# RMS-norm gains moved to feature-major columns applied after the transpose, with lead times, small DMAs and one copy reassigned

A Trainium2 kernel in Tile, reviewed for correctness before it was run.

## The reference

~~~python
import jax, jax.numpy as jnp
from jax import lax
import numpy as np
D_MODEL = 1024
BATCH = 1
SEQ = 256
DEPTH = 2
HEAD_DIM = 64
N_HEADS = D_MODEL // HEAD_DIM
D_MIX = N_HEADS * HEAD_DIM
H_A = N_HEADS // 2
H_B = N_HEADS - H_A
H_C = N_HEADS // 2
H_D = N_HEADS - H_C
D_FF = 256 * ((8 * D_MODEL + 3 * 256 - 1) // (3 * 256))
FFN_RES_WEIGHT = 0.5
Q_BLOCK = 128
MOBA_BLOCK = 256
MOBA_TOPK = 3
MOBA_Q_BLOCK = 64
DILATED_BRANCHES = ((128, 1), (512, 4), (2048, 16))
ROPE_THETA = 10000.0
RMS_EPS = 1e-6
N_EVEN = (DEPTH + 1) // 2
N_ODD = DEPTH // 2
kernel_name = 'hybrid_sb_moba_fox_dilated_macaron'
def rms_norm(x, g):
    xf = x.astype(jnp.float32)
    y = xf * lax.rsqrt(jnp.mean(xf * xf, axis=-1, keepdims=True) + RMS_EPS)
    return (y * g.astype(jnp.float32)).astype(x.dtype)
def swiglu(x, w_gate, w_up, w_down):
    return (jax.nn.silu(x @ w_gate) * (x @ w_up)) @ w_down
def rope_tables(seq):
    inv = 1.0 / (ROPE_THETA ** (jnp.arange(0, HEAD_DIM, 2, dtype=jnp.float32) / HEAD_DIM))
    ang = jnp.arange(seq, dtype=jnp.float32)[:, None] * inv[None, :]
    return jnp.cos(ang), jnp.sin(ang)
def apply_rope(x, cos, sin):
    x1, x2 = jnp.split(x, 2, axis=-1)
    c = cos.astype(x.dtype)
    s = sin.astype(x.dtype)
    return jnp.concatenate([x1 * c - x2 * s, x2 * c + x1 * s], axis=-1)
def split_heads(t, n_heads):
    b, s, _ = t.shape
    return t.reshape(b, s, n_heads, HEAD_DIM).transpose(0, 2, 1, 3)
def merge_heads(t):
    b, h, s, d = t.shape
    return t.transpose(0, 2, 1, 3).reshape(b, s, h * d)
def to_query_blocks(t, blk):
    b, h, s = t.shape[:3]
    t = t.reshape(b, h, s // blk, blk, *t.shape[3:])
    return jnp.moveaxis(t, 2, 0)
def from_query_blocks(t):
    n, b, h, blk, d = t.shape
    return jnp.moveaxis(t, 0, 2).reshape(b, h, n * blk, d)
def stick_breaking_attention(q, k, v):
    b, h, s, dh = q.shape
    scale = dh ** -0.5
    kpos = jnp.arange(s)
    def one_block(args):
        q_blk, i = args
        qpos = i * Q_BLOCK + jnp.arange(Q_BLOCK)
        strict = kpos[None, :] < qpos[:, None]
        z = jnp.einsum('bhqd,bhkd->bhqk', q_blk, k).astype(jnp.float32) * scale
        log_keep = jnp.where(strict, jax.nn.log_sigmoid(-z), 0.0)
        suffix = lax.cumsum(log_keep, axis=3, reverse=True)
        between = jnp.concatenate([suffix[..., 1:], jnp.zeros_like(suffix[..., :1])], axis=-1)
        weight = jnp.where(strict, jnp.exp(jax.nn.log_sigmoid(z) + between), 0.0)
        return jnp.einsum('bhqk,bhkd->bhqd', weight.astype(v.dtype), v)
    out = lax.map(one_block, (to_query_blocks(q, Q_BLOCK), jnp.arange(s // Q_BLOCK)))
    return from_query_blocks(out)
def moba_attention(q, k, v):
    b, h, s, dh = q.shape
    scale = dh ** -0.5
    n_kb = -(-s // MOBA_BLOCK)
    pad = n_kb * MOBA_BLOCK - s
    k_pad = jnp.pad(k, ((0, 0), (0, 0), (0, pad), (0, 0)))
    v_pad = jnp.pad(v, ((0, 0), (0, 0), (0, pad), (0, 0)))
    k_blocks = k_pad.reshape(b, h, n_kb, MOBA_BLOCK, dh)
    v_blocks = v_pad.reshape(b, h, n_kb, MOBA_BLOCK, dh)
    k_mean = jnp.mean(k_blocks.astype(jnp.float32), axis=3)
    top_k = min(MOBA_TOPK, n_kb)
    bi = jnp.arange(b)[:, None, None, None]
    hi = jnp.arange(h)[None, :, None, None]
    blk_ids = jnp.arange(n_kb)
    local = jnp.arange(MOBA_BLOCK)
    n_sel = top_k * MOBA_BLOCK
    def one_block(args):
        q_blk, i = args
        q0 = i * MOBA_Q_BLOCK
        qpos = q0 + jnp.arange(MOBA_Q_BLOCK)
        own = q0 // MOBA_BLOCK
        gate = jnp.einsum('bhqd,bhnd->bhqn', q_blk.astype(jnp.float32), k_mean)
        gate = jnp.where(blk_ids < own, gate, -jnp.inf)
        _, sel = lax.top_k(gate, top_k)
        sel_ok = jnp.arange(top_k) < own
        k_sel = k_blocks[bi, hi, sel]
        v_sel = v_blocks[bi, hi, sel]
        s_sel = jnp.einsum('bhqd,bhqnkd->bhqnk', q_blk, k_sel).astype(jnp.float32) * scale
        s_sel = jnp.where(sel_ok[:, None], s_sel, -jnp.inf).reshape(b, h, MOBA_Q_BLOCK, n_sel)
        k_own = lax.dynamic_slice_in_dim(k_pad, own * MOBA_BLOCK, MOBA_BLOCK, axis=2)
        v_own = lax.dynamic_slice_in_dim(v_pad, own * MOBA_BLOCK, MOBA_BLOCK, axis=2)
        s_own = jnp.einsum('bhqd,bhkd->bhqk', q_blk, k_own).astype(jnp.float32) * scale
        s_own = jnp.where(own * MOBA_BLOCK + local[None, :] <= qpos[:, None], s_own, -jnp.inf)
        p = jax.nn.softmax(jnp.concatenate([s_sel, s_own], axis=-1), axis=-1).astype(v.dtype)
        p_sel = p[..., :n_sel].reshape(b, h, MOBA_Q_BLOCK, top_k, MOBA_BLOCK)
        p_own = p[..., n_sel:]
        return (jnp.einsum('bhqnk,bhqnkd->bhqd', p_sel, v_sel)
                + jnp.einsum('bhqk,bhkd->bhqd', p_own, v_own))
    out = lax.map(one_block, (to_query_blocks(q, MOBA_Q_BLOCK), jnp.arange(s // MOBA_Q_BLOCK)))
    return from_query_blocks(out)
def forgetting_attention(q, k, v, log_f):
    b, h, s, dh = q.shape
    scale = dh ** -0.5
    c = jnp.cumsum(log_f, axis=-1)
    kpos = jnp.arange(s)
    def one_block(args):
        q_blk, c_blk, i = args
        qpos = i * Q_BLOCK + jnp.arange(Q_BLOCK)
        logits = (jnp.einsum('bhqd,bhkd->bhqk', q_blk, k).astype(jnp.float32) * scale
                  + c_blk[..., :, None] - c[..., None, :])
        logits = jnp.where(kpos[None, :] <= qpos[:, None], logits, -jnp.inf)
        p = jax.nn.softmax(logits, axis=-1).astype(v.dtype)
        return jnp.einsum('bhqk,bhkd->bhqd', p, v)
    out = lax.map(one_block, (to_query_blocks(q, Q_BLOCK), to_query_blocks(c, Q_BLOCK),
                              jnp.arange(s // Q_BLOCK)))
    return from_query_blocks(out)
def dilated_window_attention(q, k, v):
    b, h, s, dh = q.shape
    scale = dh ** -0.5
    def one_block(args):
        q_blk, i = args
        qpos = i * Q_BLOCK + jnp.arange(Q_BLOCK)
        maxes, denoms, outs = [], [], []
        for window, dil in DILATED_BRANCHES:
            steps = jnp.arange(window // dil + 1)
            kpos = qpos[:, None] - dil * steps[None, :]
            idx = jnp.maximum(kpos, 0)
            k_g = jnp.take(k, idx, axis=2)
            v_g = jnp.take(v, idx, axis=2)
            logits = jnp.einsum('bhqd,bhqnd->bhqn', q_blk, k_g).astype(jnp.float32) * scale
            logits = jnp.where(kpos >= 0, logits, -jnp.inf)
            m = jnp.max(logits, axis=-1, keepdims=True)
            e = jnp.exp(logits - m)
            l = jnp.sum(e, axis=-1, keepdims=True)
            outs.append(jnp.einsum('bhqn,bhqnd->bhqd', e, v_g.astype(jnp.float32)) / l)
            maxes.append(m)
            denoms.append(l)
        m_all = jnp.stack(maxes)
        s_all = jnp.stack(denoms) * jnp.exp(m_all - jnp.max(m_all, axis=0, keepdims=True))
        alpha = s_all / jnp.sum(s_all, axis=0, keepdims=True)
        return jnp.sum(alpha * jnp.stack(outs), axis=0).astype(v.dtype)
    out = lax.map(one_block, (to_query_blocks(q, Q_BLOCK), jnp.arange(s // Q_BLOCK)))
    return from_query_blocks(out)
def mix_stick_moba(xn, w_in, g_q_b, g_k_b, cos, sin):
    q, k, v = jnp.split(xn @ w_in, 3, axis=-1)
    q, k, v = split_heads(q, N_HEADS), split_heads(k, N_HEADS), split_heads(v, N_HEADS)
    out_a = stick_breaking_attention(q[:, :H_A], k[:, :H_A], v[:, :H_A])
    q_b = apply_rope(rms_norm(q[:, H_A:], g_q_b), cos, sin)
    k_b = apply_rope(rms_norm(k[:, H_A:], g_k_b), cos, sin)
    out_b = moba_attention(q_b, k_b, v[:, H_A:])
    return merge_heads(jnp.concatenate([out_a.astype(xn.dtype), out_b.astype(xn.dtype)], axis=1))
def mix_forget_dilated(xn, w_in, b_f, g_q_c, g_k_c, g_q_d, g_k_d, cos, sin):
    proj = xn @ w_in
    q, k, v = jnp.split(proj[..., :3 * D_MIX], 3, axis=-1)
    q, k, v = split_heads(q, N_HEADS), split_heads(k, N_HEADS), split_heads(v, N_HEADS)
    log_f = jax.nn.log_sigmoid((proj[..., 3 * D_MIX:] + b_f).astype(jnp.float32)).transpose(0, 2, 1)
    q_c = rms_norm(q[:, :H_C], g_q_c)
    k_c = rms_norm(k[:, :H_C], g_k_c)
    out_c = forgetting_attention(q_c, k_c, v[:, :H_C], log_f)
    q_d = apply_rope(rms_norm(q[:, H_C:], g_q_d), cos, sin)
    k_d = apply_rope(rms_norm(k[:, H_C:], g_k_d), cos, sin)
    out_d = dilated_window_attention(q_d, k_d, v[:, H_C:])
    return merge_heads(jnp.concatenate([out_c.astype(xn.dtype), out_d.astype(xn.dtype)], axis=1))
def setup_inputs(seed: int = 0) -> dict:
    key = jax.random.key(seed)
    ks = jax.random.split(key, 20)
    def normal(k, shape, scale):
        return jax.random.normal(k, shape, jnp.float32) * scale
    def gain(k, shape):
        return 1.0 + 0.02 * jax.random.normal(k, shape, jnp.float32)
    return {
        'x': normal(ks[0], (BATCH, SEQ, D_MODEL), 1.0),
        'norm_ffn1': gain(ks[1], (DEPTH, D_MODEL)),
        'ffn1_w_gate': normal(ks[2], (DEPTH, D_MODEL, D_FF), D_MODEL ** -0.5),
        'ffn1_w_up': normal(ks[3], (DEPTH, D_MODEL, D_FF), D_MODEL ** -0.5),
        'ffn1_w_down': normal(ks[4], (DEPTH, D_FF, D_MODEL), D_FF ** -0.5),
        'norm_mix': gain(ks[5], (DEPTH, D_MODEL)),
        'w_in_ab': normal(ks[6], (N_EVEN, D_MODEL, 3 * D_MIX), D_MODEL ** -0.5),
        'g_q_b': gain(ks[7], (N_EVEN, HEAD_DIM)),
        'g_k_b': gain(ks[8], (N_EVEN, HEAD_DIM)),
        'w_in_cd': normal(ks[9], (N_ODD, D_MODEL, 3 * D_MIX + H_C), D_MODEL ** -0.5),
        'b_f': normal(ks[10], (N_ODD, H_C), 0.1),
        'g_q_c': gain(ks[11], (N_ODD, HEAD_DIM)),
        'g_k_c': gain(ks[12], (N_ODD, HEAD_DIM)),
        'g_q_d': gain(ks[13], (N_ODD, HEAD_DIM)),
        'g_k_d': gain(ks[14], (N_ODD, HEAD_DIM)),
        'w_out': normal(ks[15], (DEPTH, D_MIX, D_MODEL), D_MIX ** -0.5),
        'norm_ffn2': gain(ks[16], (DEPTH, D_MODEL)),
        'ffn2_w_gate': normal(ks[17], (DEPTH, D_MODEL, D_FF), D_MODEL ** -0.5),
        'ffn2_w_up': normal(ks[18], (DEPTH, D_MODEL, D_FF), D_MODEL ** -0.5),
        'ffn2_w_down': normal(ks[19], (DEPTH, D_FF, D_MODEL), D_FF ** -0.5),
    }
def reference(x, norm_ffn1, ffn1_w_gate, ffn1_w_up, ffn1_w_down, norm_mix, w_in_ab, g_q_b, g_k_b,
              w_in_cd, b_f, g_q_c, g_k_c, g_q_d, g_k_d, w_out, norm_ffn2, ffn2_w_gate, ffn2_w_up,
              ffn2_w_down):
    cos, sin = rope_tables(x.shape[1])
    for layer in range(DEPTH):
        j = layer // 2
        x = x + FFN_RES_WEIGHT * swiglu(rms_norm(x, norm_ffn1[layer]), ffn1_w_gate[layer],
                                        ffn1_w_up[layer], ffn1_w_down[layer])
        xn = rms_norm(x, norm_mix[layer])
        if layer % 2 == 0:
            mixed = mix_stick_moba(xn, w_in_ab[j], g_q_b[j], g_k_b[j], cos, sin)
        else:
            mixed = mix_forget_dilated(xn, w_in_cd[j], b_f[j], g_q_c[j], g_k_c[j],
                                       g_q_d[j], g_k_d[j], cos, sin)
        x = x + mixed @ w_out[layer]
        x = x + FFN_RES_WEIGHT * swiglu(rms_norm(x, norm_ffn2[layer]), ffn2_w_gate[layer],
                                        ffn2_w_up[layer], ffn2_w_down[layer])
    return x
_drawn_inputs = setup_inputs
def setup_inputs(seed=0):
    import zlib
    import numpy as np
    out = dict(_drawn_inputs(seed))
    spreads = {}
    factors = {'norm_ffn1': 4.433,
     'norm_mix': 3.46,
     'g_q_b': 8.0,
     'g_k_b': 8.0,
     'b_f': 6.388,
     'g_q_c': 21.405,
     'g_k_c': 22.801,
     'g_q_d': 8.0,
     'g_k_d': 8.0,
     'norm_ffn2': 5.673}
    for name, (base, spread) in spreads.items():
        noise = np.random.default_rng([zlib.crc32(name.encode()), seed]).standard_normal(out[name].shape)
        drawn = base * np.exp(spread * noise) if base else spread * noise
        out[name] = __import__('jax').numpy.asarray(drawn.astype(out[name].dtype))
    for name, factor in factors.items():
        out[name] = (out[name] * factor).astype(out[name].dtype)
    return out
~~~

## The kernel before

This version passed the check below.

~~~python
import numpy as np
from contextlib import ExitStack
import concourse.bass as bass
import concourse.tile as tile
from concourse import mybir
from concourse._compat import with_exitstack
F32 = mybir.dt.float32
F32R = mybir.dt.float32r
BF = mybir.dt.bfloat16
AF = mybir.ActivationFunctionType
ALU = mybir.AluOpType
AX = mybir.AxisListType
PE = mybir.EngineType.PE
P = 128
TAIL = 3
LEAD_R, LEAD_N, LEAD_F, OVER = 14.0, 10.0, 8.0, 4
LEAD_X = ((1.7, 1.7), (1.7, 3.0))
LEAD_0 = 3.0
PACE = ((6.0, 6.0), (6.0, 6.0))
HP = P // 2
D = 1024
KT = D // P
DFF = 2816
FT = DFF // P
SEQ = 256
HD = 64
EPS = 1e-6
NEG = -3.0e38
_CONST_COLS = {}
def _host_consts():
    r = np.arange(P)
    row, col = r[:, None], r[None, :]
    parts = {}
    parts["ident"] = np.eye(P)
    d_off = P + row - col
    d_dia = row - col
    def weight(d):
        w = (d <= 128) * 1.0 + (d % 4 == 0) + (d % 16 == 0)
        return np.where(d >= 0, w, 0.0)
    one = np.ones((P, P))
    parts["neg_d"] = np.where(weight(d_off) == 0, NEG, 0.0)
    parts["neg_q"] = np.where(col > row, NEG, 0.0)
    parts["neg_t"] = np.where(row >= col, NEG, 0.0)
    parts["le"] = np.where(row <= col, 1.0, 0.0)
    parts["w_dil"] = np.concatenate([weight(d_dia), weight(d_off), weight(d_dia)], axis=1)
    parts["suf"] = np.where(row > col, -1.0, 0.0)
    parts["nones"] = -one
    inv = np.float32(1.0) / (np.float32(10000.0) ** (np.arange(0, HD, 2, dtype=np.float32) / np.float32(HD)))
    ang = np.arange(SEQ, dtype=np.float32)[:, None] * inv[None, :]
    c, s = np.cos(ang), np.sin(ang)
    cc = np.concatenate([c, c], axis=1).reshape(2, P, HD).transpose(1, 0, 2).reshape(P, 2 * HD)
    ss = np.concatenate([-s, s], axis=1).reshape(2, P, HD).transpose(1, 0, 2).reshape(P, 2 * HD)
    parts["cc"] = cc
    parts["ss"] = ss
    o = 0
    for n, a in parts.items():
        _CONST_COLS[n] = (o, a.shape[1])
        o += a.shape[1]
    return np.concatenate([a.astype(np.float32) for a in parts.values()], axis=1)
_CONSTS = _host_consts()
def bcast_rows(ap, offset, n):
    return bass.AP(tensor=ap.tensor, offset=ap.offset + offset, ap=[[0, P], [1, n]])
class Weave:
    def __init__(self):
        self.t = 0.0
        self.tasks = []
    def spawn(self, gen, delay=0.0):
        task = [self.t + delay, gen, False]
        self.tasks.append(task)
        return task
    def _run(self, task):
        try:
            task[0] = self.t + next(task[1])
        except StopIteration:
            task[2] = True
            self.tasks.remove(task)
    def poll(self):
        while self.tasks:
            task = min(self.tasks, key=lambda k: k[0])
            if task[0] > self.t:
                return
            self._run(task)
    def join(self, *tasks):
        while not all(k[2] for k in tasks):
            task = min(self.tasks, key=lambda k: k[0])
            self.t = max(self.t, task[0])
            self._run(task)
@with_exitstack
def trunk(ctx, tc, a, out):
    nc = tc.nc
    const = ctx.enter_context(tc.tile_pool(name="const", bufs=1))
    keep = ctx.enter_context(tc.tile_pool(name="keep", bufs=1))
    raw_p = ctx.enter_context(tc.tile_pool(name="raw", bufs=3))
    spl_p = ctx.enter_context(tc.tile_pool(name="spl", bufs=9))
    gain_p = ctx.enter_context(tc.tile_pool(name="gain", bufs=1))
    xpool = ctx.enter_context(tc.tile_pool(name="xp", bufs=1))
    small = ctx.enter_context(tc.tile_pool(name="small", bufs=4))
    hgp = ctx.enter_context(tc.tile_pool(name="hg", bufs=1))
    psum = ctx.enter_context(tc.tile_pool(name="psum", bufs=2, space=bass.MemoryType.PSUM))
    ctx.enter_context(tc.manual_schedule(engines={PE}))
    pe = Weave()
    seen = {}
    def nm(s):
        seen[s] = seen.get(s, 0) + 1
        return f"{s}_{seen[s]}"
    def bank(tag, bufs):
        return psum.tile([P, 512], F32, tag=tag, bufs=bufs, name=nm(tag))
    def acc():
        return bank("acc", 3)
    def obank():
        return bank("o", 1)
    def zbank():
        return bank("z", 2)
    def pair():
        return psum.tile([P, 2, 512], F32, tag="tt", bufs=1, name=nm("tt"))
    def mm(o, lhsT, rhs, start, stop=True, at_once=1):
        n = int(np.prod(rhs.shape[1:]))
        nc.tensor.matmul(o, lhsT, rhs, start=start, stop=stop, skip_group_check=True)
        pe.t += max(0.107, n * (4 if rhs.dtype == F32 else 1) / 2400) / at_once
    def mm3(ps, xh, xl, wh, wl, first, last):
        mm(ps, xh, wh, first, False)
        mm(ps, xh, wl, False, False)
        mm(ps, xl, wh, False, last)
    def transposes(*srcs):
        tb, n, vs = pair(), 0, []
        for src in srcs:
            n0 = n
            for j in range(src.shape[-1] // P):
                for b in range(2):
                    r = slice(b * HP, (b + 1) * HP)
                    nc.tensor.transpose(tb[:, b, n * HP:(n + 1) * HP], src[r, j * P:(j + 1) * P], ident[r, r])
                n += 1
                pe.t += 0.065
            vs.append(tb[:, :, n0 * HP:n * HP].rearrange("p b (c t) -> p c b t", t=HP))
        return vs
    def halves(v):
        return v.rearrange("p c (b t) -> p c b t", t=HP)
    x = [keep.tile([P, D], F32, name=f"x{t}") for t in range(2)]
    ident = const.tile([P, P], F32, name="ident")
    ones = const.tile([P, P], F32, name="ones")
    mhalf = const.tile([P, 16], F32, name="mhalf")
    nc.gpsimd.memset(ones, 1.0)
    nc.gpsimd.memset(mhalf, -0.5)
    def load_x(t):
        nc.sync.dma_start(x[t], a["x"][0, t * P:(t + 1) * P, :])
    def load_gain(src, layer, queue=nc.scalar):
        g = gain_p.tile([P, D], F32, tag="gain", name=nm("gain"))
        queue.dma_start(g, bcast_rows(src, layer * D, D))
        return g
    identb = const.tile([P, P], BF, name="identb")
    negb = const.tile([P, 3, P], BF, name="negb")
    late = {}
    def load_consts():
        c0 = _CONST_COLS["le"][0]
        cst = const.tile([P, _CONSTS.shape[1] - c0], F32, name="cst")
        nc.sync.dma_start(cst, a["consts"][:, c0:])
        tmp = raw_p.tile([P, c0 - P], F32, tag="raw", name="tmp")
        nc.sync.dma_start(tmp, a["consts"][:, P:c0])
        nc.gpsimd.tensor_copy(identb, ident)
        nc.gpsimd.tensor_copy(negb.rearrange("p a b -> p (a b)"), tmp[:, 0:3 * P])
        late["cst"] = cst, c0
    def cv(n):
        o, w = _CONST_COLS[n]
        cst, c0 = late["cst"]
        return cst[:, o - c0:o - c0 + w]
    def rpow(ss, n, width):
        m = small.tile([P, width], F32, tag=f"ms{width}", bufs=2, name=nm("ms"))
        nc.vector.tensor_scalar(m, ss, 1.0 / n, EPS, op0=ALU.mult, op1=ALU.add)
        r = small.tile([P, width], F32, tag=f"rp{width}", bufs=2, name=nm("rp"))
        nc.gpsimd.tensor_tensor(r, m, mhalf[:, :width], op=ALU.pow)
        return r
    first_units = []
    def unit(src, shape):
        w = raw_p.tile([P, *shape], F32, tag="raw", name=nm("raw"))
        n = shape[0] // 2
        if first_units:
            for i in range(2):
                nc.sync.dma_start(w[:, i * n:(i + 1) * n], src[:, i * n:(i + 1) * n])
            first_units.pop()()
        else:
            nc.sync.dma_start(w, src)
        parts = []
        for i in range(2):
            wi = w[:, i * n:(i + 1) * n]
            hi = spl_p.tile([P, n, shape[1]], F32R, tag="hi", name=nm("hi"))
            lo = spl_p.tile([P, n, shape[1]], F32R, tag="lo", name=nm("lo"))
            nc.scalar.copy(hi, wi)
            nc.vector.tensor_sub(lo, wi, hi.bitcast(F32))
            parts.append((hi, lo))
        return lambda k: tuple(v[:, k % n] for v in parts[k // n])
    def col_units(src, c0, width):
        per = 4 if width > 256 else 8
        us = [unit(src[k0 * P:(k0 + per) * P, c0:c0 + width].rearrange("(k p) n -> p k n", p=P), [per, width])
              for k0 in range(0, KT, per)]
        return lambda k: us[k // per](k % per)
    def split_evac(v, hi, lo):
        nc.scalar.copy(halves(hi), v)
        nc.vector.tensor_sub(halves(lo), v, halves(hi).bitcast(F32))
    def residual(ps, t, h, scale):
        sl = slice(h * 512, (h + 1) * 512)
        nc.vector.scalar_tensor_tensor(x[t][:, sl], ps, scale, x[t][:, sl], op0=ALU.mult, op1=ALU.add)
    class Normed:
        def __init__(self, g, wide=False):
            self.hi, self.lo = [xpool.tile([P, KT, SEQ], F32R, tag=f"xt{i}", name=nm("xt")) for i in range(2)]
            self.rb = xpool.tile([P, SEQ], F32, tag="rb", name=nm("rb")) if wide else None
            self.g, self.r, self.ready, self.rdone, self.xg = g, [None, None], [[], []], [None, None], [[], []]
        def start(self, t, h, ps, scale):
            self.ready[t].append(pe.spawn(self.transpose(t, h, ps, scale, LEAD_X[t][h])))
        def transpose(self, t, h, ps, scale, lead):
            tk, sl, kk = slice(t * P, (t + 1) * P), slice(h * 512, (h + 1) * 512), slice(4 * h, 4 * h + 4)
            residual(ps, t, h, scale)
            xg = xpool.tile([P, 512], F32, tag="xg", bufs=2, name=nm("xg"))
            nc.vector.tensor_mul(xg, x[t][:, sl], self.g[:, sl])
            self.xg[t].append(xg)
            yield lead
            split_evac(*transposes(xg), self.hi[:, kk, tk], self.lo[:, kk, tk])
            if h == 1:
                self.rdone[t] = pe.spawn(self.inverse(t, self.xg[t]))
        def both(self, t, gains, lead):
            self.ready[t].append(pe.spawn(self.transpose_both(t, gains, lead)))
        def transpose_both(self, t, gains, lead):
            for h in range(2):
                xg = xpool.tile([P, 512], F32, tag="xg", bufs=2, name=nm("xg"))
                nc.vector.tensor_mul(xg, x[t][:, h * 512:(h + 1) * 512], gains[h])
                self.xg[t].append(xg)
            yield lead
            tk = slice(t * P, (t + 1) * P)
            for h, v in enumerate(transposes(*self.xg[t])):
                split_evac(v, self.hi[:, 4 * h:4 * h + 4, tk], self.lo[:, 4 * h:4 * h + 4, tk])
            self.rdone[t] = pe.spawn(self.inverse(t, self.xg[t]))
        def inverse(self, t, junk):
            sq = small.tile([P, 2], F32, tag="sq", bufs=2, name=nm("sq"))
            for h in range(2):
                nc.scalar.activation(junk[h], x[t][:, h * 512:(h + 1) * 512], AF.Square, accum_out=sq[:, h:h + 1])
            ss = small.tile([P, 1], F32, tag="ss", name=nm("ss"))
            nc.vector.tensor_add(ss, sq[:, 0:1], sq[:, 1:2])
            self.r[t] = rpow(ss, D, 1)
            if self.rb is None:
                return
            diag = xpool.tile([P, P], F32, tag="diag", name=nm("diag"))
            nc.gpsimd.tensor_mul(diag, ident, self.r[t].to_broadcast([P, P]))
            yield 5.0
            tb = acc()
            mm(tb[:, :P], ones, diag, True)
            nc.scalar.copy(self.rb[:, t * P:(t + 1) * P], tb[:, :P])
    def token_major(xt, src, c0, new, done, width=512):
        w = col_units(src, c0, width)
        for t in range(2):
            pe.join(*xt.ready[t])
            tk = slice(t * P, (t + 1) * P)
            ps = new()
            for k in range(KT):
                wh, wl = w(k)
                mm3(ps[:, :width], xt.hi[:, k, tk], xt.lo[:, k, tk], wh, wl, k == 0, k == KT - 1)
                pe.poll()
            done(t, ps)
    def feature_major(xt, src, c0, width, new, done):
        w = col_units(src, c0, width)
        pe.join(*xt.rdone)
        for f in range(width // P):
            if f % 2 == 0:
                ps = new()
            pf = ps[:, (f % 2) * SEQ:(f % 2 + 1) * SEQ]
            fc = slice(f * P, (f + 1) * P)
            for k in range(KT):
                wh, wl = w(k)
                mm(pf, wh[:, fc], xt.hi[:, k], k == 0, False)
                mm(pf, wh[:, fc], xt.lo[:, k], False, False)
                mm(pf, wl[:, fc], xt.hi[:, k], False, k == KT - 1)
                pe.poll()
            if f % 2 == 1:
                done(f // 2, ps)
    def row_gemm(lhs, src, row0, tail, n_units, done, tasks=()):
        pss = {}
        units = []
        def run(u, t, hs):
            for k in range(2):
                hi, lo = units[u](k)
                kk = 2 * u + k
                for h in hs:
                    if (t, h) not in pss:
                        pss[t, h] = obank() if (t, h) == (1, 1) else acc()
                    mm3(pss[t, h], lhs(t, 0, kk), lhs(t, 1, kk), hi[:, h * 512:(h + 1) * 512],
                        lo[:, h * 512:(h + 1) * 512], kk == 0, kk == 2 * n_units - 1)
                    pe.poll()
        for u in range(n_units):
            r0 = row0 + 2 * u * P
            units.append(unit(src[r0:r0 + 2 * P, :].rearrange("(k p) n -> p k n", p=P), [2, D]))
            if u == 2:
                pe.join(*tasks)
            if u < n_units - tail:
                run(u, 0, (0, 1))
                run(u, 1, (0, 1))
        for t in range(2):
            for h in range(2):
                for u in range(n_units - tail, n_units):
                    run(u, t, (h,))
                done(t, h, pss[t, h])
    def ffn(layer, wg, wu, wd, xt, done, between=None):
        with tc.tile_pool(name=nm("ffn"), bufs=1) as fp:
            hh = fp.tile([P, FT, SEQ], F32R, name=nm("hh"))
            hl = fp.tile([P, FT, SEQ], F32R, name=nm("hl"))
            sg, hs, last = {}, [None, None], []
            def new(tag, bufs):
                return fp.tile([P, 512], F32, tag=tag, bufs=bufs, name=nm(tag))
            def gate(t, pg, n):
                pe.join(xt.rdone[t]) if xt.r[t] is None else None
                sg[t] = new("sg", 4)
                nc.scalar.activation(sg[t][:, :n], pg[:, :n], AF.Silu, scale=xt.r[t])
            def up(t, pu, c0, n):
                hs[t] = new("h", 4)
                nc.vector.tensor_mul(hs[t][:, :n], pu[:, :n], sg[t][:, :n])
                if t == 1:
                    last.append(pe.spawn(hidden(list(hs), c0, n), 1.2))
            def hidden(hs, c0, n):
                ft, m = c0 // P, n // P
                for t, v in enumerate(transposes(*[h[:, :n] for h in hs])):
                    split_evac(v, hh[:, ft:ft + m, t * P:(t + 1) * P], hl[:, ft:ft + m, t * P:(t + 1) * P])
                yield 0.0
            c0 = 0
            for n in (512, 512, 512, 512, 384, 384):
                token_major(xt, wg[layer], c0, acc, lambda t, ps: gate(t, ps, n), n)
                token_major(xt, wu[layer], c0, zbank, lambda t, ps: up(t, ps, c0, n), n)
                c0 += n
            half = []
            for t in range(2):
                half.append(small.tile([P, 1], F32, tag="half", bufs=2, name=nm("half")))
                nc.gpsimd.tensor_scalar(half[t], xt.r[t], 0.5, 0.0, op0=ALU.mult, op1=ALU.add)
            if between is not None:
                between()
            row_gemm(lambda t, i, k: (hh, hl)[i][:, k, t * P:(t + 1) * P], wd[layer], 0, TAIL, FT // 2,
                     lambda t, h, ps: done(t, h, ps, half[t]), last)
    def half_swap(fn):
        for i in range(2):
            fn(slice(32 * i, 32 * i + 32), slice(32 - 32 * i, 64 - 32 * i))
    def head_gain(src, rope, scale, i=0):
        if not rope:
            gp = hgp.tile([P, 16], F32, name=nm("hg"))[:, 0:1]
            for j in range(2):
                nc.scalar.dma_start(gp[j * HD:(j + 1) * HD], src.rearrange("o d -> d o"))
            if scale != 1.0:
                nc.gpsimd.tensor_scalar(gp, gp, scale, 0.0, op0=ALU.mult, op1=ALU.add)
            return gp
        g = hgp.tile([P, HD], F32, tag=f"g{i}", name=nm("hg"))
        nc.scalar.dma_start(g, bcast_rows(src, 0, HD))
        if scale != 1.0:
            nc.gpsimd.tensor_scalar(g, g, scale, 0.0, op0=ALU.mult, op1=ALU.add)
        gc = hgp.tile([P, 2, HD], F32, tag=f"gc{i}", name=nm("gc"))
        gs = hgp.tile([P, 2, HD], F32, tag=f"gs{i}", name=nm("gs"))
        cc = cv("cc").rearrange("p (t d) -> p t d", d=HD)
        ss = cv("ss").rearrange("p (t d) -> p t d", d=HD)
        for t in range(2):
            nc.gpsimd.tensor_mul(gc[:, t], cc[:, t], g)
            half_swap(lambda u, v: nc.gpsimd.tensor_mul(gs[:, t, u], ss[:, t, u], g[:, v]))
        return gc, gs
    def mix_gains(layer):
        if layer == 0:
            return [(head_gain(a["g_q_b"], True, 0.125), head_gain(a["g_k_b"], True, 1.0, 1))]
        return [(head_gain(a["g_q_d"], True, 0.125), head_gain(a["g_k_d"], True, 1.0, 1)),
                (head_gain(a["g_q_c"], False, 0.125), head_gain(a["g_k_c"], False, 1.0))]
    def mix(layer, xt, gains, done):
        with tc.tile_pool(name=nm("mix"), bufs=1) as mp:
            _mix(mp, layer, xt, gains, done)
    def _mix(mp, layer, xt, gains, done):
        def new(tag, width=512, bufs=2, dt=F32):
            return mp.tile([P, width], dt, tag=tag, bufs=bufs, name=nm(tag))
        def heads(v):
            return v.rearrange("p (h d) -> p h d", d=HD)
        def over_heads(v, n=8):
            return v.unsqueeze(1).to_broadcast([P, n, v.shape[-1]])
        def project_v(c0, vs):
            def take(t, ps):
                vs[t] = new(f"v{t}")
                nc.scalar.activation(vs[t], ps, AF.Copy, scale=xt.r[t])
            token_major(xt, w, c0, acc, take)
        def project_plain(c0, scale, tag):
            qT = mp.tile([P, 4, SEQ], F32, tag=tag, bufs=2, name=nm(tag))
            feature_major(xt, w, c0, 512, acc, lambda i, ps: nc.vector.scalar_tensor_tensor(
                qT[:, 2 * i:2 * i + 2], ps.rearrange("p (f t) -> p f t", t=SEQ), scale,
                xt.rb.unsqueeze(1).to_broadcast([P, 2, SEQ]), op0=ALU.mult, op1=ALU.mult))
            return qT, []
        def project_norm(c0, g, tag):
            qT = mp.tile([P, 4, SEQ], F32, tag=tag, bufs=2, name=nm(tag))
            tasks = []
            rope = isinstance(g, tuple)
            def norm(t, ps):
                sq = new("sq")
                nc.scalar.activation(sq, ps, AF.Square, scale=xt.r[t])
                ss = small.tile([P, 8], F32, tag="hss", name=nm("hss"))
                nc.vector.tensor_reduce(ss, heads(sq), axis=AX.X, op=ALU.add)
                r = rpow(ss, HD, 8)
                qn = new("qn")
                nc.vector.scalar_tensor_tensor(heads(qn), heads(ps), xt.r[t],
                                               r.unsqueeze(2).to_broadcast([P, 8, HD]), op0=ALU.mult, op1=ALU.mult)
                if rope:
                    gc, gs = g
                    o, sw = new("qs"), new("sq")
                    half_swap(lambda u, v: nc.gpsimd.tensor_mul(
                        heads(sw)[:, :, u], heads(qn)[:, :, v], over_heads(gs[:, t, u])))
                    nc.vector.tensor_mul(heads(o), heads(qn), over_heads(gc[:, t]))
                    nc.vector.tensor_add(o, o, sw)
                    yield LEAD_R
                else:
                    o = qn
                    yield LEAD_N
                nc.scalar.activation(halves(qT[:, :, t * P:(t + 1) * P]), transposes(o)[0], AF.Copy,
                                     scale=1.0 if rope else g)
            token_major(xt, w, c0, acc, lambda t, ps: tasks.append(pe.spawn(norm(t, ps))))
            return qT, tasks
        def forget():
            ck = mp.tile([P, 4, SEQ], F32R, name="ck")
            cq = mp.tile([P, 4, SEQ], F32R, name="cq")
            wf = raw_p.tile([P, KT, P], F32, tag="raw", name="wf")
            nc.gpsimd.memset(wf, 0.0)
            nc.scalar.dma_start(wf[:, :, 0:8], w[:, 3072:3080].rearrange("(k p) n -> p k n", p=P))
            bf = mp.tile([8, 224], F32, name="bf")[:, 0:1]
            nc.scalar.dma_start(bf, a["b_f"].rearrange("o h -> h o"))
            wfh = spl_p.tile([P, KT, P], F32R, tag="hi", name="wfh")
            wfl = spl_p.tile([P, KT, P], F32R, tag="lo", name="wfl")
            nc.scalar.copy(wfh, wf)
            nc.vector.tensor_sub(wfl, wf, wfh.bitcast(F32))
            pe.join(*xt.rdone)
            ps = acc()
            for k in range(KT):
                mm(ps[:, :SEQ], wfh[:, k], xt.hi[:, k], k == 0, False)
                mm(ps[:, :SEQ], wfh[:, k], xt.lo[:, k], False, False)
                mm(ps[:, :SEQ], wfl[:, k], xt.hi[:, k], False, k == KT - 1)
            def rest():
                y = mp.tile([8, SEQ], F32, tag="t1", bufs=4, name="lgy")
                e = mp.tile([8, SEQ], F32, tag="t1", bufs=4, name="lge")
                nc.vector.tensor_mul(y, ps[:8, :SEQ], xt.rb[:8])
                nc.vector.tensor_scalar(y, y, bf, None, op0=ALU.add)
                nc.scalar.activation(e, y, AF.Abs)
                nc.scalar.activation(e, e, AF.Exp, scale=-1.0)
                nc.scalar.activation(e, e, AF.Ln, bias=1.0)
                nc.vector.scalar_tensor_tensor(y, y, 0.0, e, op0=ALU.min, op1=ALU.subtract)
                yield LEAD_F
                tb = acc()
                for t in range(2):
                    nc.tensor.transpose(tb[:, 8 * t:8 * t + 8], y[:, t * P:(t + 1) * P], ident[:8, :8])
                lg = mp.tile([P, 2, 16], F32, name="lg")[:, :, 0:8]
                nc.vector.tensor_copy(lg, tb[:, 0:16].rearrange("p (t h) -> p t h", h=8))
                yield 1.0
                tb = acc()
                mm(tb[:8, 0:P], lg[:, 0], cv("le"), True)
                mm(tb[:8, P:SEQ], lg[:, 1], cv("le"), False)
                mm(tb[:8, P:SEQ], lg[:, 0], ones, False)
                ch = mp.tile([8, SEQ], F32R, tag="t1", bufs=4, name="ch")
                cl = raw_p.tile([8, 4, SEQ], F32, tag="raw", name="cl")
                nc.vector.tensor_copy(ch, tb[:8, :SEQ])
                nc.vector.tensor_copy(cl[:, 2], ch.bitcast(F32))
                nc.vector.tensor_sub(cl[:, 3], tb[:8, :SEQ], cl[:, 2])
                nc.vector.tensor_scalar_mul(cl[:, 0:2], cl[:, 2:4], -1.0)
                rows = raw_p.tile([P, 2, 4, SEQ], F32, tag="raw", name="rows")
                nc.gpsimd.memset(rows, 0.0)
                for s in range(2):
                    b0 = s * HD
                    nc.gpsimd.memset(rows[b0:b0 + 4], 1.0)
                    for i in range(2):
                        for j in range(2):
                            nc.sync.dma_start(rows[b0 + 2 * i + j:b0 + 2 * i + j + 1, i],
                                              cl[s::2, 2 * i + j])
                for i, dst in enumerate((ck, cq)):
                    nc.scalar.copy(dst, rows[:, i])
            return (ck, cq), [pe.spawn(rest())]
        class Group:
            def __init__(self, kind, q, k, vs, lf, after, pace, other=None):
                self.kind, self.q, self.k, self.vs, self.lf = kind, q, k, vs, lf
                self.z, self.pT, self.oT = {}, {}, {}
                self.issued = 0
                self.task = pe.spawn(self.run(after, pace, other))
            def run(self, after, pace, other):
                while not (all(k[2] for k in after) and (other is None or other.issued >= OVER)):
                    yield 0.2
                yield 0.6
                stick = self.kind == "stick"
                a_, b_ = (self.stick_a, self.stick_b) if stick else (self.soft_a, self.soft_b)
                for i in range(4 + 2):
                    if i < 4:
                        a_(i)
                    if 0 <= i - 1 < 4:
                        b_(i - 1)
                    if 0 <= i - 2 < 4:
                        while None in self.vs:
                            yield 0.5
                        self.c(i - 2)
                        if i % 2 == 1:
                            self.out((i - 2) // 2)
                    self.issued += 1
                    if i < 5:
                        yield pace if i < 4 else 2.5
            def half(self, s):
                return slice(s * HD, s * HD + HD)
            def mask(self, z, i):
                zd = z.rearrange("p (b c) -> p b c", c=256)[:, :, 0:P]
                mm(zd, identb, negb[:, i:i + 1].to_broadcast([P, 2, P]), True)
            def stick_a(self, p):
                zs = [zbank(), zbank()]
                n = 384
                for z in zs:
                    self.mask(z, 2)
                for ks, qs, r in ((slice(0, P), slice(0, SEQ), slice(0, 256)), (slice(P, SEQ), slice(P, SEQ), slice(256, n))):
                    for s, z in enumerate(zs):
                        mm(z[:, r], self.k[self.half(s), p, ks], self.q[self.half(s), p, qs], False, at_once=2)
                for s, z in enumerate(zs):
                    t1, sp, ls = new("t1", n, 4), new("sp", n, 4), new("ls", n, 4)
                    nc.scalar.activation(t1, z[:, :n], AF.Abs)
                    nc.scalar.activation(t1, t1, AF.Exp, scale=-1.0)
                    nc.scalar.activation(t1, t1, AF.Ln, bias=1.0)
                    nc.vector.scalar_tensor_tensor(sp, z[:, :n], 0.0, t1, op0=ALU.max, op1=ALU.add)
                    nc.vector.scalar_tensor_tensor(ls, z[:, :n], 0.0, t1, op0=ALU.min, op1=ALU.subtract)
                    self.z[2 * p + s] = sp, ls
            def stick_b(self, p):
                b = pair()
                parts = [self.z.pop(2 * p + s) for s in range(2)]
                for s, (sp, ls) in enumerate(parts):
                    mm(b[:, s, 0:256], cv("suf"), sp[:, 0:256], True)
                    mm(b[:, s, 128:256], cv("nones"), sp[:, 256:384], False)
                    mm(b[:, s, 256:384], cv("suf"), sp[:, 256:384], False)
                self.pT[p] = new("pT", 768, 2)
                for s, (sp, ls) in enumerate(parts):
                    nc.vector.tensor_add(ls, ls, b[:, s, :384])
                    nc.scalar.activation(self.pT[p][:, s * 384:(s + 1) * 384], ls, AF.Exp)
            def soft_a(self, p):
                zs = [zbank(), zbank()]
                for z in zs:
                    if self.kind == "dil":
                        mm(z[:, 128:384], identb, negb[:, 0:2], True)
                        mm(z[:, 0:128], identb, negb[:, 1], False)
                    else:
                        self.mask(z, 1)
                ch = ((slice(P, SEQ), slice(0, SEQ), slice(128, 384)), (slice(0, P), slice(0, P), slice(0, 128)))
                for qs, ks, r in ch:
                    for s, z in enumerate(zs):
                        mm(z[:, r], self.q[self.half(s), p, qs], self.k[self.half(s), p, ks], False, at_once=2)
                if self.lf:
                    ck, cq = self.lf
                    for qs, ks, r in ch:
                        for s, z in enumerate(zs):
                            mm(z[:, r], cq[self.half(s), p, qs], ck[self.half(s), p, ks], False, at_once=2)
                for s, z in enumerate(zs):
                    m = small.tile([P, 2], F32, tag="mx", name=nm("mx"))
                    l = small.tile([P, 2], F32, tag="l", name=nm("l"))
                    pr = new("t1", 384, 4)
                    rs = (slice(0, 128), slice(128, 384))
                    for i, r in enumerate(rs):
                        nc.vector.tensor_reduce(m[:, i:i + 1], z[:, r], axis=AX.X, op=ALU.max, negate=True)
                        if self.kind == "dil":
                            nc.scalar.activation(pr[:, r], z[:, r], AF.Exp, bias=m[:, i:i + 1])
                            nc.vector.scalar_tensor_tensor(pr[:, r], pr[:, r], 1.0, cv("w_dil")[:, r], op0=ALU.mult,
                                                           op1=ALU.mult, accum_out=l[:, i:i + 1])
                        else:
                            nc.scalar.activation(pr[:, r], z[:, r], AF.Exp, bias=m[:, i:i + 1],
                                                 accum_out=l[:, i:i + 1])
                    nc.vector.reciprocal(l, l)
                    for i, r in enumerate(rs):
                        nc.vector.tensor_scalar(pr[:, r], pr[:, r], l[:, i:i + 1], None, op0=ALU.mult)
                    self.z[2 * p + s] = pr
            def soft_b(self, p):
                vs = transposes(*[self.z.pop(2 * p + s) for s in range(2)])
                self.pT[p] = new("pT", 768, 2)
                for s, v in enumerate(vs):
                    pT = self.pT[p][:, s * 384:(s + 1) * 384].rearrange("p (c t) -> p c t", t=P)
                    (nc.vector.tensor_copy, nc.scalar.copy)[s](halves(pT), v)
            def c(self, p):
                if p % 2 == 0:
                    self.ob = obank()
                c0 = (p % 2) * SEQ
                pT = self.pT.pop(p)
                for t, (r0, r1) in enumerate(((0, 256), (256, 384))):
                    for s in range(2):
                        o = self.ob[s * HD:s * HD + HD, c0 + t * P:c0 + SEQ]
                        mm(o, self.vs[t][:, (2 * p + s) * HD:(2 * p + s + 1) * HD], pT[:, s * 384 + r0:s * 384 + r1],
                           t == 0 and p % 2 == 0, at_once=2)
            def out(self, half):
                hi = mp.tile([P, 2, SEQ], F32R, tag="oh", bufs=2, name=nm("oh"))
                lo = mp.tile([P, 2, SEQ], F32R, tag="ol", bufs=2, name=nm("ol"))
                v = self.ob.rearrange("p (c t) -> p c t", t=SEQ)
                nc.scalar.copy(hi, v)
                nc.vector.tensor_sub(lo, v, hi.bitcast(F32))
                self.oT[half] = hi, lo
            def lhs(self, t, i, k):
                return self.oT[k // 2][i][:, k % 2, t * P:(t + 1) * P]
        def out_rows(lhs, src, r0):
            for h in range(2):
                us = unit(src[r0:r0 + 512, h * 512:(h + 1) * 512].rearrange("(k p) n -> p k n", p=P), [4, 512])
                for t in range(2):
                    ps = acc()
                    for k in range(4):
                        mm3(ps, lhs(t, 0, k), lhs(t, 1, k), *us(k), k == 0, k == 3)
                        pe.poll()
                    residual(ps, t, h, 1.0)
        ca, cb = 0, 512
        lf, lt = None, []
        w = a["w_in_ab" if layer == 0 else "w_in_cd"][0]
        gq, gk = gains[0]
        q2, tq = project_norm(cb, gq, "qT")
        k2, tk = project_norm(D + cb, gk, "kT")
        tc.keep_in_program_order(nc.scalar.preload_act_table_set("natural_log_exp_and_others"))
        v2, v1 = [None, None], [None, None]
        first = Group("soft" if layer == 0 else "dil", q2, k2, v2, None, tq + tk, PACE[layer][0])
        project_v(2 * D + cb, v2)
        if layer == 0:
            q1, tq = project_plain(ca, 0.125, "qT")
            k1, tk = project_plain(D + ca, 1.0, "kT")
        else:
            lf, lt = forget()
            q1, tq = project_norm(ca, gains[1][0], "qT")
            k1, tk = project_norm(D + ca, gains[1][1], "kT")
        second = Group("stick" if layer == 0 else "soft", q1, k1, v1, lf, tq + tk + lt, PACE[layer][1], first)
        project_v(2 * D + ca, v1)
        pe.join(first.task)
        out_rows(first.lhs, a["w_out"][layer], cb)
        pe.join(second.task)
        row_gemm(second.lhs, a["w_out"][layer], ca, 2, 2, lambda t, h, ps: done(t, h, ps, 1.0))
    grow = raw_p.tile([1, D], F32, tag="raw", name="grow")
    nc.scalar.dma_start(grow, a["norm_ffn1"][0:1, :])
    load_x(0)
    nc.scalar.dma_start(ident, a["consts"][:, 0:P])
    g0 = gain_p.tile([P, D], F32, tag="gain", name="g0")
    gb = [acc(), acc()]
    for h in range(2):
        mm(gb[h], ones[0:1, :], grow[:, h * 512:(h + 1) * 512], True)
        nc.scalar.copy(g0[:, h * 512:(h + 1) * 512], gb[h])
    xt = Normed(g0)
    def second_tile():
        load_x(1)
        xt.both(1, [g0[:, h * 512:(h + 1) * 512] for h in range(2)], LEAD_0)
    xt.both(0, gb, LEAD_X[0][0])
    first_units.extend([lambda: None, second_tile])
    def finish(t, h, ps, scale):
        sl = slice(h * 512, (h + 1) * 512)
        residual(ps, t, h, scale)
        nc.sync.dma_start(out[0, t * P:(t + 1) * P, sl], x[t][:, sl])
    for layer in range(2):
        nxt = Normed(load_gain(a["norm_mix"], layer), True)
        gains = []
        def between():
            if layer == 0:
                load_consts()
            gains.extend(mix_gains(layer))
        ffn(layer, a["ffn1_w_gate"], a["ffn1_w_up"], a["ffn1_w_down"], xt, nxt.start, between)
        xt = nxt
        nxt = Normed(load_gain(a["norm_ffn2"], layer))
        mix(layer, xt, gains, nxt.start)
        xt = nxt
        if layer == 0:
            nxt = Normed(load_gain(a["norm_ffn1"], 1))
        ffn(layer, a["ffn2_w_gate"], a["ffn2_w_up"], a["ffn2_w_down"], xt, nxt.start if layer == 0 else finish)
        xt = nxt
_INS = ["x", "norm_ffn1", "ffn1_w_gate", "ffn1_w_up", "ffn1_w_down", "norm_mix", "w_in_ab", "g_q_b", "g_k_b",
        "w_in_cd", "b_f", "g_q_c", "g_k_c", "g_q_d", "g_k_d", "w_out", "norm_ffn2", "ffn2_w_gate", "ffn2_w_up",
        "ffn2_w_down"]
def kernel(**inputs):
    import concourse.bacc as _bacc
    from concourse.bass_utils import run_bass_kernel_spmd as _run
    nc = _bacc.Bacc("TRN2", target_bir_lowering=False, num_devices=1)
    arrays, args = {}, {}
    for name in _INS + ["consts"]:
        v = _CONSTS if name == "consts" else np.asarray(inputs[name])
        v = np.ascontiguousarray(v)
        arrays[f"in_{name}"] = v
        args[name] = nc.dram_tensor(f"in_{name}", v.shape, mybir.dt.from_np(v.dtype), kind="ExternalInput").ap()
    out = nc.dram_tensor("out_x", (1, SEQ, D), F32, kind="ExternalOutput").ap()
    with tile.TileContext(nc, schedule_with_timeline_sim=True) as tc:
        trunk(tc, args, out)
    r = _run(nc, [arrays], core_ids=[0])
    return r.results[0]["out_x"]
~~~

## The change

The six norm gain vectors are loaded once as 48 rows, transposed on the PE into columns of `gains_t`, and applied per partition while the transposed activations leave PSUM. This removes the broadcast gain loads and the 4 KiB gain buffer. Each 128-token tile is now transposed in one go after its second residual, and one Square pass over the whole row gives the norm. Small gain and forget-gate DMAs move to the GpSimd queue, and the `ck`/`cq` copies move to GpSimd, to unload the sync and scalar queues.

~~~diff
--- before.py
+++ after.py
@@ -13,9 +13,9 @@
 PE = mybir.EngineType.PE
 P = 128
 TAIL = 3
 LEAD_R, LEAD_N, LEAD_F, OVER = 14.0, 10.0, 8.0, 4
-LEAD_X = ((1.7, 1.7), (1.7, 3.0))
+LEAD_X = (1.5, 1.5)
 LEAD_0 = 3.0
 PACE = ((6.0, 6.0), (6.0, 6.0))
 HP = P // 2
 D = 1024
@@ -91,9 +91,8 @@
     const = ctx.enter_context(tc.tile_pool(name="const", bufs=1))
     keep = ctx.enter_context(tc.tile_pool(name="keep", bufs=1))
     raw_p = ctx.enter_context(tc.tile_pool(name="raw", bufs=3))
     spl_p = ctx.enter_context(tc.tile_pool(name="spl", bufs=9))
-    gain_p = ctx.enter_context(tc.tile_pool(name="gain", bufs=1))
     xpool = ctx.enter_context(tc.tile_pool(name="xp", bufs=1))
     small = ctx.enter_context(tc.tile_pool(name="small", bufs=4))
     hgp = ctx.enter_context(tc.tile_pool(name="hg", bufs=1))
     psum = ctx.enter_context(tc.tile_pool(name="psum", bufs=2, space=bass.MemoryType.PSUM))
@@ -141,13 +140,22 @@
     mhalf = const.tile([P, 16], F32, name="mhalf")
     nc.gpsimd.memset(ones, 1.0)
     nc.gpsimd.memset(mhalf, -0.5)
     def load_x(t):
-        nc.sync.dma_start(x[t], a["x"][0, t * P:(t + 1) * P, :])
-    def load_gain(src, layer, queue=nc.scalar):
-        g = gain_p.tile([P, D], F32, tag="gain", name=nm("gain"))
-        queue.dma_start(g, bcast_rows(src, layer * D, D))
-        return g
+        for h in range(2):
+            sl = slice(h * 512, (h + 1) * 512)
+            nc.sync.dma_start(x[t][:, sl], a["x"][0, t * P:(t + 1) * P, sl])
+    gains_t = const.tile([P, 256], F32, name="gains_t")
+    def gain(n, layer):
+        c0 = (2 * n + layer) * KT
+        return gains_t[:, c0:c0 + KT]
+    def load_gains():
+        rows = raw_p.tile([6 * KT, P], F32, tag="raw", name="grows")
+        for i, n in enumerate(("norm_ffn1", "norm_mix", "norm_ffn2")):
+            nc.scalar.dma_start(rows[2 * KT * i:2 * KT * (i + 1)], a[n].rearrange("l (k p) -> (l k) p", p=P))
+        tb = acc()
+        nc.tensor.transpose(tb[:, :6 * KT], rows, ident[:6 * KT, :6 * KT])
+        nc.vector.tensor_copy(gains_t[:, :6 * KT], tb[:, :6 * KT])
     identb = const.tile([P, P], BF, name="identb")
     negb = const.tile([P, 3, P], BF, name="negb")
     late = {}
     def load_consts():
@@ -202,39 +210,29 @@
     class Normed:
         def __init__(self, g, wide=False):
             self.hi, self.lo = [xpool.tile([P, KT, SEQ], F32R, tag=f"xt{i}", name=nm("xt")) for i in range(2)]
             self.rb = xpool.tile([P, SEQ], F32, tag="rb", name=nm("rb")) if wide else None
-            self.g, self.r, self.ready, self.rdone, self.xg = g, [None, None], [[], []], [None, None], [[], []]
+            self.g, self.r, self.ready, self.rdone = g, [None, None], [[], []], [None, None]
         def start(self, t, h, ps, scale):
-            self.ready[t].append(pe.spawn(self.transpose(t, h, ps, scale, LEAD_X[t][h])))
-        def transpose(self, t, h, ps, scale, lead):
-            tk, sl, kk = slice(t * P, (t + 1) * P), slice(h * 512, (h + 1) * 512), slice(4 * h, 4 * h + 4)
             residual(ps, t, h, scale)
-            xg = xpool.tile([P, 512], F32, tag="xg", bufs=2, name=nm("xg"))
-            nc.vector.tensor_mul(xg, x[t][:, sl], self.g[:, sl])
-            self.xg[t].append(xg)
-            yield lead
-            split_evac(*transposes(xg), self.hi[:, kk, tk], self.lo[:, kk, tk])
             if h == 1:
-                self.rdone[t] = pe.spawn(self.inverse(t, self.xg[t]))
-        def both(self, t, gains, lead):
-            self.ready[t].append(pe.spawn(self.transpose_both(t, gains, lead)))
-        def transpose_both(self, t, gains, lead):
-            for h in range(2):
-                xg = xpool.tile([P, 512], F32, tag="xg", bufs=2, name=nm("xg"))
-                nc.vector.tensor_mul(xg, x[t][:, h * 512:(h + 1) * 512], gains[h])
-                self.xg[t].append(xg)
-            yield lead
-            tk = slice(t * P, (t + 1) * P)
-            for h, v in enumerate(transposes(*self.xg[t])):
-                split_evac(v, self.hi[:, 4 * h:4 * h + 4, tk], self.lo[:, 4 * h:4 * h + 4, tk])
-            self.rdone[t] = pe.spawn(self.inverse(t, self.xg[t]))
-        def inverse(self, t, junk):
-            sq = small.tile([P, 2], F32, tag="sq", bufs=2, name=nm("sq"))
-            for h in range(2):
-                nc.scalar.activation(junk[h], x[t][:, h * 512:(h + 1) * 512], AF.Square, accum_out=sq[:, h:h + 1])
+                self.begin(t, LEAD_X[t])
+        def begin(self, t, lead):
+            self.ready[t].append(pe.spawn(self.transpose(t), lead))
+        def transpose(self, t):
+            tk, halfs = slice(t * P, (t + 1) * P), [slice(h * 512, (h + 1) * 512) for h in range(2)]
+            for h, v in enumerate(transposes(*[x[t][:, sl] for sl in halfs])):
+                kk = slice(4 * h, 4 * h + 4)
+                xg = xpool.tile([P, 4, P], F32, tag="xg", bufs=2, name=nm("xg"))
+                nc.vector.tensor_mul(halves(xg), v, self.g[:, kk].unsqueeze(2).unsqueeze(3).to_broadcast([P, 4, 2, HP]))
+                nc.scalar.copy(self.hi[:, kk, tk], xg)
+                nc.vector.tensor_sub(self.lo[:, kk, tk], xg, self.hi[:, kk, tk].bitcast(F32))
+            self.rdone[t] = pe.spawn(self.inverse(t))
+            yield 0.0
+        def inverse(self, t):
+            junk = xpool.tile([P, D], BF, tag="junk", name=nm("junk"))
             ss = small.tile([P, 1], F32, tag="ss", name=nm("ss"))
-            nc.vector.tensor_add(ss, sq[:, 0:1], sq[:, 1:2])
+            nc.scalar.activation(junk, x[t], AF.Square, accum_out=ss)
             self.r[t] = rpow(ss, D, 1)
             if self.rb is None:
                 return
             diag = xpool.tile([P, P], F32, tag="diag", name=nm("diag"))
@@ -323,9 +321,9 @@
                 token_major(xt, wu[layer], c0, zbank, lambda t, ps: up(t, ps, c0, n), n)
                 c0 += n
             half = []
             for t in range(2):
-                half.append(small.tile([P, 1], F32, tag="half", bufs=2, name=nm("half")))
+                half.append(small.tile([P, 1], F32, tag="half", bufs=4, name=nm("half")))
                 nc.gpsimd.tensor_scalar(half[t], xt.r[t], 0.5, 0.0, op0=ALU.mult, op1=ALU.add)
             if between is not None:
                 between()
             row_gemm(lambda t, i, k: (hh, hl)[i][:, k, t * P:(t + 1) * P], wd[layer], 0, TAIL, FT // 2,
@@ -336,14 +334,14 @@
     def head_gain(src, rope, scale, i=0):
         if not rope:
             gp = hgp.tile([P, 16], F32, name=nm("hg"))[:, 0:1]
             for j in range(2):
-                nc.scalar.dma_start(gp[j * HD:(j + 1) * HD], src.rearrange("o d -> d o"))
+                nc.gpsimd.dma_start(gp[j * HD:(j + 1) * HD], src.rearrange("o d -> d o"))
             if scale != 1.0:
                 nc.gpsimd.tensor_scalar(gp, gp, scale, 0.0, op0=ALU.mult, op1=ALU.add)
             return gp
         g = hgp.tile([P, HD], F32, tag=f"g{i}", name=nm("hg"))
-        nc.scalar.dma_start(g, bcast_rows(src, 0, HD))
+        nc.gpsimd.dma_start(g, bcast_rows(src, 0, HD))
         if scale != 1.0:
             nc.gpsimd.tensor_scalar(g, g, scale, 0.0, op0=ALU.mult, op1=ALU.add)
         gc = hgp.tile([P, 2, HD], F32, tag=f"gc{i}", name=nm("gc"))
         gs = hgp.tile([P, 2, HD], F32, tag=f"gs{i}", name=nm("gs"))
@@ -457,12 +455,12 @@
                     b0 = s * HD
                     nc.gpsimd.memset(rows[b0:b0 + 4], 1.0)
                     for i in range(2):
                         for j in range(2):
-                            nc.sync.dma_start(rows[b0 + 2 * i + j:b0 + 2 * i + j + 1, i],
+                            nc.gpsimd.dma_start(rows[b0 + 2 * i + j:b0 + 2 * i + j + 1, i],
                                               cl[s::2, 2 * i + j])
                 for i, dst in enumerate((ck, cq)):
-                    nc.scalar.copy(dst, rows[:, i])
+                    nc.gpsimd.tensor_copy(dst, rows[:, i])
             return (ck, cq), [pe.spawn(rest())]
         class Group:
             def __init__(self, kind, q, k, vs, lf, after, pace, other=None):
                 self.kind, self.q, self.k, self.vs, self.lf = kind, q, k, vs, lf
@@ -612,41 +610,35 @@
         pe.join(first.task)
         out_rows(first.lhs, a["w_out"][layer], cb)
         pe.join(second.task)
         row_gemm(second.lhs, a["w_out"][layer], ca, 2, 2, lambda t, h, ps: done(t, h, ps, 1.0))
-    grow = raw_p.tile([1, D], F32, tag="raw", name="grow")
-    nc.scalar.dma_start(grow, a["norm_ffn1"][0:1, :])
     load_x(0)
     nc.scalar.dma_start(ident, a["consts"][:, 0:P])
-    g0 = gain_p.tile([P, D], F32, tag="gain", name="g0")
-    gb = [acc(), acc()]
-    for h in range(2):
-        mm(gb[h], ones[0:1, :], grow[:, h * 512:(h + 1) * 512], True)
-        nc.scalar.copy(g0[:, h * 512:(h + 1) * 512], gb[h])
-    xt = Normed(g0)
+    load_gains()
+    xt = Normed(gain(0, 0))
     def second_tile():
         load_x(1)
-        xt.both(1, [g0[:, h * 512:(h + 1) * 512] for h in range(2)], LEAD_0)
-    xt.both(0, gb, LEAD_X[0][0])
+        xt.begin(1, LEAD_0)
+    xt.begin(0, 0.0)
     first_units.extend([lambda: None, second_tile])
     def finish(t, h, ps, scale):
         sl = slice(h * 512, (h + 1) * 512)
         residual(ps, t, h, scale)
         nc.sync.dma_start(out[0, t * P:(t + 1) * P, sl], x[t][:, sl])
     for layer in range(2):
-        nxt = Normed(load_gain(a["norm_mix"], layer), True)
+        nxt = Normed(gain(1, layer), True)
         gains = []
         def between():
             if layer == 0:
                 load_consts()
             gains.extend(mix_gains(layer))
         ffn(layer, a["ffn1_w_gate"], a["ffn1_w_up"], a["ffn1_w_down"], xt, nxt.start, between)
         xt = nxt
-        nxt = Normed(load_gain(a["norm_ffn2"], layer))
+        nxt = Normed(gain(2, layer))
         mix(layer, xt, gains, nxt.start)
         xt = nxt
         if layer == 0:
-            nxt = Normed(load_gain(a["norm_ffn1"], 1))
+            nxt = Normed(gain(0, 1))
         ffn(layer, a["ffn2_w_gate"], a["ffn2_w_up"], a["ffn2_w_down"], xt, nxt.start if layer == 0 else finish)
         xt = nxt
 _INS = ["x", "norm_ffn1", "ffn1_w_gate", "ffn1_w_up", "ffn1_w_down", "norm_mix", "w_in_ab", "g_q_b", "g_k_b",
         "w_in_cd", "b_f", "g_q_c", "g_k_c", "g_q_d", "g_k_d", "w_out", "norm_ffn2", "ffn2_w_gate", "ffn2_w_up",
~~~

## The check

The check is the build for the chip, then a run in the instruction-level simulator with its race detector on. The run must end, and the outputs must be finite and agree with the reference within bounds. The ways it can end:

A. it passes
B. a data race: two accesses to the same memory (SBUF, PSUM or DRAM) that nothing orders, a PSUM bank conflict among them
C. a semaphore race: a wait that different increments can meet, or an increment or clear that is not ordered with a wait and can change what the wait sees
D. deadlock or hang: instructions wait on each other for ever, whether the build finds the cycle, the simulator stops, or the run times out
E. NaN or inf turns up in an output or on the way
F. wrong values: finite, but they differ from the reference by more than the check allows
G. a read of memory that was never written or still holds another tile's data, or an access out of bounds
H. the build refuses the kernel: no space, an operand or instruction that the hardware rules do not allow, or a check of the builder such as low-precision accumulation
I. the chip stops the program with an error

## The review, before the run

**Gain layout.** `a[n].rearrange("l (k p) -> (l k) p", p=P)` gives 16 rows per norm, and row `16*i + 8*l + k` holds features `128k..128k+127`. After the transpose, `gain(n, layer)` starts at column `(2n+layer)*8`, which is the same index. All four call sites use the right pair: (0,0), (1,layer), (2,layer), (0,1). Only 48 of 256 columns are written, and no others are read.

**Gain transpose.** The input is [48,128], the identity `ident[:48,:48]` and the output [128,48], all F32. It has the same form as the existing 8-row transpose in `forget`. It takes one `acc` bank, where the old start took two.

**Applying the gain.** `transposes` on two 512-wide sources fills 8×64 = 512 columns in each of the two banks of `tt`, exactly its size. `v` is [P,4,2,64] and `halves(xg)` matches it. The gain becomes [P,4,1,1] broadcast to [P,4,2,64]. Three free dimensions on `v` already occurred in `split_evac`. The Trainium skill's PSUM page allows one PSUM tensor input to a VectorE instruction; here only `v` is in PSUM. Chunk `c` of half `h` is `k = 4h+c`, matching `self.g[:, kk]`. Gain-then-transpose and transpose-then-gain give the same product.

**Slots.** `xg` (2 buffers) is freed by the ScalarE copy and the VectorE subtract. These need the new `hi`/`lo`, whose single slot is freed by the old tensor's matmuls. All of those precede the `row_gemm` that calls `start`, so the fixed PE order contains no cycle. `tt` is freed by two VectorE multiplies. `junk` has one buffer and one accessor per tile. PSUM remains 3+1+2+2 = 8 banks.

**Weave order.** `transpose` ends in `yield 0.0`. Its task ties with the new `inverse` task, comes first in the list, and so finishes before `join` returns. `inverse` runs in that poll or the next one and sets `r[t]`, well before `gate` or `norm` reads it after 24 matmuls. `rdone` is assigned before any join on it, because `token_major` joins `ready[t]` first. At the start, `first_units.pop()` runs `second_tile` on the first unit, so `ready[1]` is filled before t = 1 needs it.

**Residual timing.** `residual` is now emitted directly in `start`. The transpose is spawned only at h = 1, after both halves of `x[t]`. The Square of `x[t]` is traced before `out_rows` changes `x`, since `feature_major` or `forget` joins `rdone`.

**Square into bf16.** `junk` is BF and is never read; `ss` is F32. The Trainium skill's activation-table page says the accumulator adds fp32 results, so the narrow output should not matter. A builder rule on bf16 output with `accum_out` is a small risk.

**GpSimd moves.** The DMAs do not cast: `cl` and `rows` are both F32. The memset, DMA and copy on `rows` all go through tracked tiles, so Tile orders them. SWDGE descriptors use the reserved scratch.

`nc.gpsimd.tensor_copy(dst, rows[:, i])` writes F32R from GpSimd, which the earlier version never did. If rounding were skipped, `ch` is already rounded, 0 and 1 are exact, and the low part is tiny. Values should hold, leaving only a possible refusal by the build. This line deserves the least trust.

**Space.** Against the earlier version: −4 KiB gain, +1 KiB `gains_t`, +2 KiB `junk`. `sq` leaves and `half` gains two small buffers. The total falls by about 1 KiB, so it fits where the old one did.

**Leads.** The `inverse` matmul into `acc` shifts by a few matmuls. Its reader is a ScalarE copy into `rb`, whose old readers are long past, so no bank waits on a later PE instruction.

Chances: A 83%, B 2%, C 2%, D 4%, E 1%, F 3%, G 1%, H 3%, I 1%.

Forecast: A.

## The result

The version passed the check. It also gave the right result on a Trainium2 chip.

## Which parts matter

Each of these was run through the same check:

- the change without its part at lines 327 to 340 (from `half.append(small.tile([P, 1], F32, tag="half", bufs=2, name=nm("half"`) of the kernel before: passed the check
- the change without its part at lines 345 to 464 (from `nc.scalar.dma_start(g, bcast_rows(src, 0, HD))`) of the kernel before: passed the check

## Why

**Gain columns.** `load_gains` puts 16 rows per norm into `rows`, with layer outside and k-tile inside. Row `16*i + 8*l + k` becomes column `8*(2*i + l) + k`, which is what `c0 = (2 * n + layer) * KT` selects. The largest slice starts at 40 and ends at 48, which is also the end of the columns that `nc.vector.tensor_copy(gains_t[:, :6 * KT], tb[:, :6 * KT])` writes. An index such as `n + 3 * layer` would pick another norm's or layer's gains and give finite wrong numbers. A base above 40 would read columns that were never written.

**Gain applied after the transpose.** The gain belongs to a feature, and features are partitions once `transposes` has run. A per-partition multiply on `v` therefore equals the old free-axis multiply before the transpose. Chunk `c` of half `h` is k-tile `4 * h + c`, the same `kk` in `self.g`, `self.hi` and `self.lo`.

**One PSUM input.** In `nc.vector.tensor_mul(halves(xg), v, ...)` only `v` is in PSUM, because the gains were first copied to `gains_t`. The Trainium skill's PSUM page says a second PSUM tensor input to a VectorE instruction reads as zeros without an error. Leaving the gains in the `acc` bank would have broken that rule (not run).

**Bank size.** Two 512-wide sources give 8 chunks of 64 columns in each of the two banks of `tt`, so 512 columns, the whole bank. A third source of that width would not fit.

**Residual before transpose.** `start` traces `residual(ps, t, h, scale)` at once and calls `self.begin(t, LEAD_X[t])` only when `h == 1`. `row_gemm` calls `done` with h = 0 and then h = 1 for each t, so both halves of `x[t]` are updated in the trace before PE reads them. Spawning at `h == 0` could have let the transpose be traced before the second residual, with stale data in half of `hi` and `lo` (not run).

**Square before x changes again.** `inverse` reads `x[t]` whole. `project_plain` and `forget` join `xt.rdone`, and `out_rows` comes later, so the Square is traced first. In the FFNs, `gate` joins `rdone` if `r[t]` is still `None`.

**Task order.** `transpose` spawns `inverse` and yields 0.0. In `task[0] = self.t + next(task[1])`, `self.t` is read before the generator runs, so `transpose` keeps the time from before its eight chunks advanced `pe.t` by 0.52, while `inverse` is spawned at the later time. `min` therefore takes `transpose` first, so it ends and `join` can return. `rdone[t]` is assigned before that.

**Slots.** `hi` and `lo` have one slot each. Every matmul that reads the old pair is issued before the `row_gemm` whose `done` begins the new pair. The two `xg` buffers are read only by the ScalarE copy and the VectorE subtract. `junk` has one buffer and one accessor, and nothing reads it.

**Space.** Removing the gain tile frees 4 KiB per partition. `gains_t` costs 1 KiB and `junk` 2 KiB. PSUM stays at 3 + 1 + 2 + 2 = 8 banks.

**What the runs settle.** The change passes with `half` at two buffers and the `gp` load on the scalar queue. It also passes with the `g` load on the scalar queue, the forget-gate row DMAs on sync and the `ck`/`cq` copies on ScalarE. Neither group of edits is needed for the pass, and the full version shows that neither does harm.

**What they do not settle.** No run removed the gain layout, the merged transpose or the bf16 `junk` separately. Their explanation rests on the code and on the whole version passing. Nothing shown measures speed or gives the error against the bound.

## On a chip

A simulator pass alone leaves open whether the chip treats the new dtype choices alike, namely the GpSimd copy into F32R and the bf16 Square with an F32 `accum_out`. This version also gave the right result on a Trainium2 chip, which answers that for the run made. This rests on the code and the stated result; nothing shown covers other inputs or timing.

## The review in hindsight

The forecast of A was right. The deciding step was following the norm's data through its new order: gain index against row index, `v` as the only PSUM input, the transpose spawned only at `h == 1`, and the Square traced before `out_rows` changes `x`. The slot argument for `hi` and `lo` then removed the main deadlock candidate.

The line named as least trusted, `nc.gpsimd.tensor_copy(dst, rows[:, i])`, proved harmless. The build accepted it, and the change also passes with that line put back to ScalarE. The concern was reasonable, since GpSimd had not written F32R before, and the review had already argued that the values should hold. The bf16 `junk` worry was likewise closed by the pass.

One small gap: `half` going from two buffers to four was counted only as space. The review did not say whether the extra buffers were needed for ordering. The run with that part left out shows that two buffers still pass. The tie claimed under Weave order was also inexact: `transpose` has the earlier time, so its conclusion that `transpose` finishes first still holds.

## What to carry to other kernels

When a free-axis scale moves across a transpose, check that its axis is now the partition axis, that its column index matches the layout in which it was loaded, and that, where it is a tensor input, it has left PSUM before it meets a PSUM tensor input on VectorE. When two half-tile tasks are merged into one, check that the last writer of the tile is traced before the merged reader, and that every reader is traced before the next update. Judge queue moves and buffer counts separately from the main rewrite: here the change passed with either group of them undone.
